# A change to a kernel

A Trainium2 kernel in raw Bass. Each change is traced through the code before it is run; then its result is given, and at the end why.

## The inputs

From the reference program:

~~~python
D_MODEL = 1024
BATCH = 1
SEQ = 1024
DEPTH = 1
CHUNK = 64
HEAD_DIM = 64
N_HEADS_SB = 8
N_HEADS_FOX = 8
D_SB = N_HEADS_SB * HEAD_DIM
D_FOX = N_HEADS_FOX * HEAD_DIM
D_FF = 4 * D_MODEL
Q_BLOCK = 128
N_IN = 3 * D_SB + 3 * D_FOX + N_HEADS_FOX
N_MOD = 6
EPS = 1e-6
kernel_name = "hybrid_stickbreak_forgetting_adaln_block"
_drawn_inputs = setup_inputs
def setup_inputs(seed: int = 0) -> dict:
    key = jax.random.key(seed)
    ks = jax.random.split(key, 20)
    f32 = jnp.float32
    nrm = lambda k, shape, s: (jax.random.normal(k, shape, f32) * s)
    D = D_MODEL
    return {
        "x": nrm(ks[0], (BATCH, SEQ, D), 1.0),
        "c": nrm(ks[1], (BATCH, D), 1.0),
        "w_ada": nrm(ks[2], (DEPTH, D, N_MOD * D), 0.2 * D ** -0.5),
        "b_ada": nrm(ks[3], (DEPTH, N_MOD * D), 0.02),
        "g_mix": 1.0 + nrm(ks[4], (DEPTH, D), 0.02),
        "w_in": nrm(ks[5], (DEPTH, D, N_IN), D ** -0.5),
        "b_f": 3.0 + nrm(ks[6], (DEPTH, N_HEADS_FOX), 0.5),
        "w_gate": nrm(ks[7], (DEPTH, D, 2 * D), D ** -0.5),
        "b_gate": nrm(ks[8], (DEPTH, 2 * D), 0.02),
        "w_out_sb": nrm(ks[9], (DEPTH, D_SB, D), D_SB ** -0.5),
        "w_out_fox": nrm(ks[10], (DEPTH, D_FOX, D), D_FOX ** -0.5),
        "w_o": nrm(ks[11], (DEPTH, D, D), D ** -0.5),
        "g_mlp": 1.0 + nrm(ks[12], (DEPTH, D), 0.02),
        "w_ff1": nrm(ks[13], (DEPTH, D, D_FF), D ** -0.5),
        "b_ff1": nrm(ks[14], (DEPTH, D_FF), 0.02),
        "w_ff2": nrm(ks[15], (DEPTH, D_FF, D), D_FF ** -0.5),
        "b_ff2": nrm(ks[16], (DEPTH, D), 0.02),
        "g_final": 1.0 + nrm(ks[17], (D,), 0.02),
    }
def setup_inputs(seed=0):
    import zlib
    import numpy as np
    out = dict(_drawn_inputs(seed))
    spreads = {}
    factors = {'g_mix': 8.0,
     'b_f': 5.929,
     'b_gate': 21.994,
     'g_mlp': 8.0,
     'b_ff1': 8.0,
     'b_ff2': 200.0,
     'g_final': 24.266}
    for name, (base, spread) in spreads.items():
        noise = np.random.default_rng([zlib.crc32(name.encode()), seed]).standard_normal(out[name].shape)
        drawn = base * np.exp(spread * noise) if base else spread * noise
        out[name] = __import__('jax').numpy.asarray(drawn.astype(out[name].dtype))
    for name, factor in factors.items():
        out[name] = (out[name] * factor).astype(out[name].dtype)
    return out
~~~

## The kernel

This version passes the check below. Parts that the changes do not touch are left out, as marked.

~~~python
from contextlib import ExitStack
import concourse.bass as bass
from concourse import mybir
P = 128
D = 1024
T = 1024
KT = D // P
HALF = 512
HEADS = 8
DH = 64
D_MIX = HEADS * DH
D_FF = 4 * D
N_MOD = 6
QB = T // P
PAIRS = HEADS // 2
UNITS = 2 * QB
EPS = 1e-6
SCALE = DH ** -0.5
# ... lines 19 to 30 left out
DONE_MERGE = DONE_F + 2 * PAIRS * DONE_ITER
# ... lines 32 to 34 left out
FREE_MERGE = FREE_F + 2 * PAIRS * FREE_ITER
# ... lines 36 to 39 left out
START = 1
USE_MERGE = (2 * 2 * PAIRS, 3 * 2 * PAIRS)
# ... lines 42 to 54 left out
STEPS = UNITS + 3
def build_block(nc, x, c, w_ada, b_ada, g_mix, w_in, b_f, w_gate, b_gate, w_out_sb, w_out_fox,
# ... lines 57 to 60 left out
    ada_t, in_t, gate_t, wo_t, ff1_t = map(tiles_of, (w_ada, w_in, w_gate, w_o, w_ff1))
# ... lines 62 to 67 left out
    KB = 1024
# ... lines 69 to 73 left out
    o_split = [at(f"o_{s}", R1 + n * 32 * KB, [P, KT, T], F32R) for n, s in enumerate(("hi", "lo"))]
    h2 = [at(f"h2_{s}", R1 + n * 32 * KB, [P, KT, T], F32R) for n, s in enumerate(("hi", "lo"))]
    ada_first = at("ada_first", R1, [P, 2 * KT, D], F32)
    y_nat = at("y_nat", R1, [P, QB, D], F32)
    gain_row = at("gain_row", R1 + 32 * KB, [P, D], F32)
    x_in = at("x_in", R2, [P, KT, T], F32)
    x_scaled = at("x_scaled", R2, [P, KT, T], F32)
    sq_a = at("sq_a", R2 + 32 * KB, [P, 2, D], F32)
# ... lines 82 to 99 left out
    mixed = at("mixed", R3, [P, KT, T], F32)
# ... lines 101 to 104 left out
    ada = at("ada", R5, [P, 2, D], F32)
    ada_sum = at("ada_sum", R5 + 8 * KB, [P, D], F32)
# ... lines 107 to 135 left out
    g_sc = [small(f"g_sc{n}", [P, KT], F32) for n in range(2)]
    gt_b = small("gt_b", [P, KT], F32)
    w_f_raw = small("w_f_raw", [P, KT, HEADS], F32)
    w_f_hi = small("w_f_hi", [P, KT, HEADS], F32R)
    w_f_lo = small("w_f_lo", [P, KT, HEADS], F32R)
    eps_col = small("eps_col", [P, 1], F32)
    rms = [small(f"rms{n}", [P, QB], F32) for n in range(3)]
    rstd = [small(f"rstd{n}", [P, QB], F32) for n in range(3)]
    bf_col = small("bf_col", [HEADS, 1], F32)
    neg_max = small("neg_max", [P, 2], F32)
    row_sum = small("row_sum", [P, 2], F32)
    inv_sum = small("inv_sum", [P, 2], F32)
    with ExitStack() as ctx:
        ps = ctx.enter_context(nc.psum_tensor("ps", [P, 8, HALF], F32))
        scores = [ps[:, 2 * s:2 * s + 2, :].rearrange("p a b -> p (a b)") for s in range(2)]
        sem = lambda name: ctx.enter_context(nc.semaphore(name))
        consts_made = sem("consts_made")
        identity_made = sem("identity_made")
        small_loaded = sem("small_loaded")
# ... lines 155 to 161 stand in the diff
        x_turned, x_kept_act, x_kept_dve, x_saved = (sem(n) for n in ("x_turned", "x_kept_act", "x_kept_dve", "x_saved"))
        squared, sq_summed, stats_done, root_done, rstd_made = (
            sem(n) for n in ("squared", "sq_summed", "stats_done", "root_done", "rstd_made"))
        normed, h_hi, h_ready = sem("normed"), sem("h_hi"), sem("h_ready")
        w_loaded = [sem(f"w_loaded{b}") for b in range(2)]
        hi_split = [sem(f"hi_split{b}") for b in range(2)]
        w_split = [sem(f"w_split{b}") for b in range(2)]
        f_w_loaded, f_w_split = sem("f_w_loaded"), sem("f_w_split")
        dense_done, dense_free = sem("dense_done"), sem("dense_free")
        f_step_dve, f_step_act, f_stored, f_loaded, f_ones = (
            sem(n) for n in ("f_step_dve", "f_step_act", "f_stored", "f_loaded", "f_ones"))
        v_copied, k_hi_done, q_hi_done = sem("v_copied"), sem("k_hi_done"), sem("q_hi_done")
        scores_ready, scores_used = sem("scores_ready"), sem("scores_used")
        scanned, max_ready, inv_ready, probs_ready = (sem(n) for n in ("scanned", "max_ready", "inv_ready", "probs_ready"))
        tp_done, tp_hi, tp_free = sem("tp_done"), sem("tp_hi"), sem("tp_free")
        av_done, av_folded, av_free = sem("av_done"), sem("av_folded"), sem("av_free")
        gate_done, gate_copied = sem("gate_done"), sem("gate_copied")
        gate_saved = [sem(f"gate_saved{b}") for b in range(2)]
        gate_back = [sem(f"gate_back{b}") for b in range(2)]
        o_hi_done, o_ready = sem("o_hi_done"), sem("o_ready")
        gate_on, merge_mul, merge_sum, merge_hi = (sem(n) for n in ("gate_on", "merge_mul", "merge_sum", "merge_hi"))
        x_back = [sem(f"x_back{b}") for b in range(2)]
        act_free, hid_hi, relu_squared, hid_ready = (sem(n) for n in ("act_free", "hid_hi", "relu_squared", "hid_ready"))
        gain_loaded, y_turned, y_kept, out_saved = (sem(n) for n in ("gain_loaded", "y_turned", "y_kept", "out_saved"))
        y_scaled = [sem(f"y_scaled{b}") for b in range(2)]
        block = ctx.enter_context(nc.Block())
        @block.sync
        def _(sp):
            for t in range(KT):
                sp.dma_start(x_in[:, t, :], x_rows[t]).then_inc(x_loaded[t], 16)
            for r, v in ((COL_GMIX, g_mix), (COL_GMLP, g_mlp), (COL_BGATE, b_gate), (COL_BFF1, b_ff1),
                         (COL_C, c), (COL_GFIN, g_final.rearrange("(l d) -> l d", l=1)), (COL_BFF2, b_ff2)):
                src = rows_of(v)
                sp.dma_start(pack1[r:r + src.shape[0], :], src).then_inc(small_loaded, 16)
# ... lines 196 to 204 stand in the diff
            def load_w(b, use, parts):
                sp.wait_ge(w_split[b], START + 2 * use)
                for hf in (1, 0):
                    sp.dma_start(w_raw[b][:, 4 * hf:4 * hf + 4, :], parts[hf]).then_inc(w_loaded[b], 16)
            halves = lambda w, col: [w[:, 0:4, bass.ds(col, P)], w[:, 4:8, bass.ds(col, P)]]
            def pair_loads(G, k_col, q_col, v_col, fox):
                load_w(0, 2 * G, halves(in_t, q_col))
                load_w(1, 3 * G, halves(in_t, k_col))
# ... lines 213 to 218 stand in the diff
                    sp.wait_ge(scores_ready, UNITS * G)
                    for h in range(2):
# ... lines 221 to 232 stand in the diff
                    load_ada(G + 2, 7)
                load_w(1, 3 * G + 2, halves(gate_t, 2 * P * G + P))
            with sp.Fori(0, PAIRS) as G:
                pair_loads(G, D_MIX + P * G, P * G, 2 * D_MIX + P * G, False)
            with sp.Fori(PAIRS, 2 * PAIRS) as G:
                at_g = 3 * D_MIX - P * PAIRS + P * G
                pair_loads(G, at_g + D_MIX, at_g, at_g + 2 * D_MIX, True)
            for n in range(KT):
                load_w(n % 2, USE_MERGE[n % 2] + n // 2, [osb_t[:, :, P * n:P * n + P], ofx_t[:, :, P * n:P * n + P]])
            with sp.Fori(0, KT // 2) as n:
                for b in range(2):
                    load_w(b, USE_WO[b] + n, halves(wo_t, 2 * P * n + P * b))
            with sp.Fori(0, FF_CHUNKS) as ch:
                with sp.Fori(0, KT // 2) as n:
                    for b in range(2):
                        load_w(b, USE_FF[b] + KT * ch + n, halves(ff1_t, D * ch + 2 * P * n + P * b))
                with sp.Fori(0, KT // 2) as n:
                    for b in range(2):
                        col = 2 * P * n + P * b
                        load_w(b, USE_FF[b] + KT * ch + KT // 2 + n,
                               [ff2_t[:, bass.ds(KT * ch + 4 * hf, 4), bass.ds(col, P)] for hf in range(2)])
            scaled_by = [0, 0]
            for t in OUT_ORDER:
                by = int(t in SCALED_BY_ACT[0] + SCALED_BY_ACT[1])
                scaled_by[by] += 1
                sp.wait_ge(y_scaled[by], scaled_by[by])
                sp.dma_start(out_rows[t], y_nat[:, t, :]).then_inc(out_saved, 16)
            sp.wait_ge(out_saved, 16 * QB)
        @block.gpsimd
        def _(pool):
# ... lines 263 to 277 left out
            def split(b, use):
                one = ones[:, :].unsqueeze(1).broadcast_to([P, 4, P])
                pool.wait_ge(w_loaded[b], 32 * use + 32)
                for hf in range(2):
# ... lines 282 to 286 left out
                    nc.gpsimd.tensor_tensor(lo, raw, hi.bitcast(F32), ALU.subtract).then_inc(w_split[b], 1)
# ... lines 288 to 292 left out
            nc.gpsimd.tensor_tensor(w_f_lo[:, :, :], w_f_raw[:, :, :], w_f_hi[:, :, :].bitcast(F32),
                                    ALU.subtract).then_inc(f_w_split, 1)
            for k in range(1, KT // 2):
# ... lines 296 to 298 left out
                nc.gpsimd.tensor_tensor(ada_first[:, KT, :], ada_first[:, KT, :], ada_first[:, KT + k, :],
# ... lines 300 to 302 left out
            with pool.Fori(0, 2 * PAIRS) as G:
# ... lines 304 to 310 left out
                pool.wait_ge(gate_done, START + 4 * G + 2)
                split(1, 3 * G + 2)
                pool.wait_ge(gate_done, START + 4 * G + 4)
                split(1, 3 * G + 3)
            with pool.Fori(1, KT // 2) as n:
# ... lines 316 to 318 left out
            with pool.Fori(0, KT // 2) as n:
# ... lines 320 to 322 left out
            with pool.Fori(0, FF_CHUNKS * KT) as n:
# ... lines 324 to 327 left out
        def _(pe):
            pe.sem_inc(gate_done, START)
# ... lines 330 to 383 left out
                    mm = pe.transpose(ps[:, 2 * (t % 2) + k // 4, P * (k % 4):P * (k % 4) + P],
                                      x_in[:, t, P * k:P * k + P], ident[:, :])
                    if k % 4 == 3:
                        mm.then_inc(x_turned, 1)
            pe.wait_ge(small_loaded, 16 * 9)
            pe.transpose(ps[:, 6, 0:PACK1], pack1[:, :], ident[0:PACK1, 0:PACK1])
            pe.transpose(ps[:, 6, PACK1:PACK1 + PACK2], pack2[:, :], ident[0:PACK2, 0:PACK2]).then_inc(pack_turned, 1)
            spread_rstd(0, range(QB))
            pe.wait_ge(cols_made, 1)
            ada_total(KT)
            pe.wait_ge(mod_made, 1)
            ada_total(ADA_FIRST)
            pe.wait_ge(f_w_split, 2)
            for k in range(KT):
                pe.wait_ge(h_ready, k + 1)
                for hf in range(2):
                    mm = three(ps[0:HEADS, 2 + hf, :], None, k, h1, halves[hf], k == 0, k == KT - 1, (w_f_hi, w_f_lo))
                    if k == KT - 1:
                        mm.then_inc(dense_done, 1)
            def queries(G):
                pe.wait_ge(scores_used, START + UNITS * G)
                dense(0, 2 * G, h1, 0)
            def attend(G, fox, last=False):
                pe.wait_ge(dense_free, FREE_F + FREE_ITER * G)
                dense(1, 3 * G, h1, 2)
                pe.wait_ge(av_free, START + QB * G)
                pe.wait_ge(gate_copied, START + 4 * G)
                pe.wait_ge(mod_made, 2)
                dense(0, 2 * G + 1, h1, 6)
                def turn(idx, blocks, src):
                    if idx == 0:
                        pe.wait_ge(tp_free, START + TP_ITER * G)
                    else:
                        pe.wait_ge(tp_free, START + TP_ITER * G + idx - 1)
                    for n, blk in enumerate(blocks):
                        mm = pe.transpose(ps[:, 4 + idx % 2, P * n:P * n + P], src[:, P * blk:P * blk + P], ident[:, :])
                    mm.then_inc(tp_done, 1)
                def turn_values():
                    pe.wait_ge(v_copied, 2 * G + 2)
                    for idx in range(V_CHUNKS):
                        turn(idx, range(4 * idx, 4 * idx + 4), vT)
                def score(u):
                    h, i = divmod(u, QB)
                    if u < 2:
                        pe.wait_ge(dense_free, FREE_F + FREE_ITER * (G + 1))
                        if fox and u == 0:
                            pe.wait_ge(f_loaded, 64 * (G - PAIRS + 1))
# ... lines 431 to 434 left out
                    for c0 in range(0, n, HALF):
# ... lines 436 to 438 left out
                        if fox:
                            pe.matmul(dst, q_f[h][:, qs], k_f[h][:, ks], start=False, stop=False)
                        if c0 + HALF >= n:
                            pe.matmul(scores[u % 2][:, n - P:n], ident_b[:, :], mask_b[int(fox)][:, :],
# ... lines 443 to 450 left out
                def values(u):
                    h, i = divmod(u, QB)
                    pe.wait_ge(tp_free, START + TP_ITER * G + chunks_of(u)[-1] + 1)
                    pe.wait_ge(av_free, START + QB * G + u // 2)
                    if u == 1 and not fox:
                        pe.wait_ge(mod_made, G + 3)
                    for kb in range(i + 1):
                        q0 = P if kb == i else 0
                        for s in range(2):
                            mm = pe.matmul(ps[:, 6, q0:2 * P], v_st[:, kb, h, :, :].rearrange("p a d -> p (a d)"),
                                           wT[s][:, kb, q0:2 * P], start=(kb == 0 and s == 0), stop=(kb == i and s == 1))
                    mm.then_inc(av_done, 1)
                def gate_step(n):
                    tile, hf, quarter = n // 8, n // 4 % 2, n % 4
                    if n == 0:
                        pe.wait_ge(v_copied, 2 * G + 2)
                    elif quarter == 0:
                        pe.wait_ge(gate_copied, START + 4 * G + n // 4)
                    if quarter % 2 == 0:
                        pe.wait_ge(w_split[1], START + 2 * (3 * G + 1 + tile) + quarter // 2 + 1)
                    for k in (2 * quarter, 2 * quarter + 1):
                        mm = three(ps[:, 7, :], 1, k, h1, halves[hf], k == 0, k == KT - 1)
                    if k == KT - 1:
                        mm.then_inc(gate_done, 1)
                def gates_at(s):
                    for n, at_step in enumerate(GATE_STEPS):
                        if at_step == s:
                            gate_step(n)
                for s in range(STEPS):
                    if s == STEPS - 1 and not last:
                        queries(G + 1)
                    if s < UNITS:
                        score(s)
                    if s == 1:
                        turn_values()
                    if s == 2 and not fox:
                        ada_total(ADA_FIRST + KT * (G + 1))
                    if s in GATES_FIRST:
                        gates_at(s)
                    if s >= 3 and s % 2 == 0:
                        values(s - 3)
                    if 2 <= s < UNITS + 2:
                        turn_probs(s - 2)
                    if s not in GATES_FIRST:
                        gates_at(s)
            queries(0)
            with pe.Fori(0, PAIRS) as G:
                attend(G, False)
            with pe.Fori(PAIRS, 2 * PAIRS - 1) as G:
                attend(G, True)
            attend(2 * PAIRS - 1, True, last=True)
            pe.wait_ge(scores_used, START + 2 * PAIRS * UNITS)
            pe.wait_ge(tp_free, START + 2 * PAIRS * TP_ITER)
            pe.wait_ge(av_free, START + 2 * PAIRS * QB)
            pe.wait_ge(gate_copied, START + 8 * PAIRS)
            with pe.Fori(0, KT // 2) as n:
                for b in range(2):
                    pe.wait_ge(dense_free, FREE_MERGE - 2 + 2 * (2 * n + b))
                    for k in range(KT):
                        if k % 4 == 0:
                            pe.wait_ge(w_split[b], START + 2 * (USE_MERGE[b] + n) + k // 4 + 1)
                        pe.wait_ge(o_ready, k + 1)
                        for hf in range(2):
                            mm = three(ps[:, 4 * b + 2 * (k // 4) + hf, :], b, k, o_split, halves[hf],
                                       k % 4 == 0, k % 4 == 3)
                            if k % 4 == 3:
                                mm.then_inc(dense_done, 1)
            merged_ready = lambda k: (dense_free, FREE_MERGE + 2 * k + 2)
            def wo_tile(n, b):
                pe.wait_ge(dense_free, FREE_WO - 2 + 2 * (2 * n + b))
                dense(b, USE_WO[b] + n, merged, 2 * b, ready=merged_ready)
            with pe.Fori(0, KT // 2 - 1) as n:
                for b in range(2):
# ... lines 524 to 558 left out
            with pe.Fori(1, KT // 2) as n:
                ff1_pair(0, n)
            with pe.Fori(0, KT // 2) as n:
                for b in range(2):
                    ff2_tile(0, n, b)
            with pe.Fori(1, FF_CHUNKS - 1) as ch:
                with pe.Fori(0, KT // 2) as n:
                    ff1_pair(ch, n)
                with pe.Fori(0, KT // 2) as n:
# ... lines 568 to 570 left out
            with pe.Fori(0, KT // 2) as n:
# ... lines 572 to 584 left out
            with pe.Fori(1, KT // 2 - 1) as n:
# ... lines 586 to 601 left out
        def _(act):
# ... lines 603 to 606 left out
            A = nc.scalar.activation
            halves = [slice(0, HALF), slice(HALF, T)]
            carrier = act.alloc_register("wait_carrier")
            carried = [0]
            def carry():
                carried[0] ^= 1
                act.reg_mov(carrier, carried[0])
            def norm_hi(which, k, tmp, h):
                act.wait_ge(normed, KT * which + k + 1)
                A(h[0][:, k, :], tmp, ACT.Identity,
                  bias=mod[:, 3 * KT * which + k:3 * KT * which + k + 1]).then_inc(h_hi, 1)
            act.wait_ge(consts_made, 6)
            for t in range(QB):
                act.wait_ge(x_loaded[t], 16)
                if t >= 2:
                    act.wait_ge(x_squared, t - 1)
                A(sq_a[:, t % 2, :], x_in[:, t, :], ACT.Square, accum_out=rms[0][:, t:t + 1]).then_inc(x_squared, 1)
                act.wait_ge(x_turned, 2 * t + 1)
                A(xT[:, 0:KT // 2, P * t:P * t + P], ps[:, 2 * (t % 2), :].rearrange("p (k t) -> p k t", t=P),
                  ACT.Copy).then_inc(x_kept_act, 1)
            act.wait_ge(x_squared, QB)
# ... lines 628 to 634 stand in the diff
            act.wait_ge(x_kept_dve, QB)
            act.dma_start(xT_dram.rearrange("k p t -> p k t"), xT[:, :, :]).then_inc(x_saved, 16)
            act.wait_ge(mod_made, 2)
            for k in range(KT):
                norm_hi(0, k, x_scaled[:, k, :], h1)
            act.wait_ge(dense_done, DONE_F)
            A(f_abs[:, :], ps[0:HEADS, 2:4, :].rearrange("p a b -> p (a b)"), ACT.Abs,
              bias=bf_col[:, 0:1]).then_inc(f_step_act, 1)
            act.wait_ge(f_step_act, 1)
            A(f_abs[:, :], f_abs[:, :], ACT.Exp, scale=-1.0).then_inc(f_step_act, 1)
            act.wait_ge(f_step_act, 2)
# ... lines 646 to 652 stand in the diff
                    for h in range(2):
                        rows = slice(DH * h, DH * h + DH)
                        for to in range(2):
                            last = A(q_hi[h][DH * to:DH * to + DH, halves[hf]], ps[rows, hf, :], ACT.Copy, scale=SCALE)
                    last.then_inc(q_hi_done, 1)
                for hf in range(2):
                    act.wait_ge(dense_done, done + 2 + hf + 1)
                    A(k_st[0][0:DH, halves[hf]], ps[0:DH, 2 + hf, :], ACT.Copy)
                    A(k_st[1][DH:P, halves[hf]], ps[DH:P, 2 + hf, :], ACT.Copy).then_inc(k_hi_done, 1)
                for hf in range(2):
                    act.wait_ge(dense_done, done + 4 + hf + 1)
                    act.wait_ge(gate_saved[hf], 16 * START + 32 * G)
                    A(vT[:, halves[hf]], ps[:, 6 + hf, :], ACT.Copy).then_inc(v_copied, 1)
                def values_hi():
                    for idx in range(V_CHUNKS):
                        act.wait_ge(tp_done, TP_ITER * G + idx + 1)
                        A(v_st[:, 4 * idx:4 * idx + 4, :, 0, :],
                          ps[:, 4 + idx, :].rearrange("p (b h d) -> p b h d", h=2, d=DH), ACT.Copy).then_inc(tp_hi, 1)
                def gate_out(q):
                    act.wait_ge(gate_done, START + 4 * G + q + 1)
                    act.wait_ge(gate_saved[q % 2], 16 * START + 16 * (2 * G + q // 2))
                    A(gate_st[:, q % 2, :], ps[:, 7, :], ACT.Copy).then_inc(gate_copied, 1)
# ... lines 675 to 678 left out
                def fold_values(u):
# ... lines 680 to 682 left out
                    act.wait_ge(av_free, START + QB * G + u // 2)
                    A(fold[own, :], ps[other, 6, 0:2 * P], ACT.Copy).then_inc(av_folded, 1)
                def weights_hi(u):
                    i = u % QB
                    if i % 2 == 0:
                        act.wait_ge(av_done, START + QB * G + u // 2)
                    q0 = P * (i % 2)
                    for n, idx in enumerate(chunks_of(u)):
                        nb = min(4, i + 1 - 4 * n)
                        act.wait_ge(tp_done, TP_ITER * G + idx + 1)
                        A(wT[0][:, 4 * n:4 * n + nb, q0:q0 + P],
                          ps[:, 4 + idx % 2, 0:P * nb].rearrange("p (b q) -> p b q", q=P), ACT.Copy).then_inc(tp_hi, 1)
                def scores_out(u):
                    n = P * (u % QB + 1)
                    act.wait_ge(scores_ready, UNITS * G + u + 1)
                    if u >= 2:
                        act.wait_ge(tp_done, TP_ITER * G + chunks_of(u - 2)[-1] + 1)
                    z = scores[u % 2][:, 0:n]
                    if fox:
                        act.wait_ge(max_ready, UNITS * (G - PAIRS) + u + 1)
                        A(prob[:, u % 2, 0:n], z, ACT.Exp, bias=neg_max[:, u % 2:u % 2 + 1],
                          accum_out=row_sum[:, u % 2:u % 2 + 1]).then_inc(scores_used, 1)
                    else:
# ... lines 706 to 711 stand in the diff
                        if s == GATE_STEPS[4 * q + 3] + 1:
                            gate_out(q)
                    if s == 1:
                        values_hi()
                    if s >= 3 and s % 2 == 0:
                        fold_values(s - 3)
                    if 2 <= s < UNITS + 2:
                        weights_hi(s - 2)
                    if s < UNITS:
                        scores_out(s)
# ... lines 722 to 733 stand in the diff
            def gates_back(tile, b):
                act.dma_start(gates[:, b, :, :], both_mixers[bass.ds(tile, 1)].rearrange("a p m t -> (a p) m t")
                              ).then_inc(gate_back[b], 16)
            def merge_pair(n, last):
                for b in range(2):
                    act.wait_ge(gate_back[b], 16 * n + 16)
                    carry()
                    for m in range(2):
                        A(gates[:, b, m, :], gates[:, b, m, :], ACT.Sigmoid,
                          bias=cols[:, bass.ds(COL_BGATE + KT * m + 2 * n + b, 1)]).then_inc(gate_on, 1)
                    if not (last and b == 1):
                        act.wait_ge(dense_free, FREE_MERGE + 2 * (2 * n + b))
                        if b == 0:
                            gates_back(2 * n + 1, 1)
                        else:
                            gates_back(2 * n + 2, 0)
                    for hf in range(2):
                        act.wait_ge(merge_sum, 4 * n + 2 * b + hf + 1)
                        carry()
                        A(merged[0][:, bass.ds(2 * n + b, 1), halves[hf]].rearrange("p a t -> p (a t)"),
                          gates[:, b, 0, halves[hf]], ACT.Copy).then_inc(merge_hi, 1)
            act.wait_ge(dense_free, FREE_MERGE)
            gates_back(0, 0)
            with act.Fori(0, KT // 2 - 1) as n:
                merge_pair(n, False)
            merge_pair(KT // 2 - 1, True)
            def root(which, hf):
                act.wait_ge(stats_done, 2 * which - 1 + hf)
                A(rms[which][:, 4 * hf:4 * hf + 4], ps[:, 0, 4 * hf:4 * hf + 4], ACT.Sqrt, bias=eps_col[:, 0:1],
                  scale=1.0 / D).then_inc(root_done, 1)
            def square(n):
                if n >= 2:
                    act.wait_ge(sq_summed, n - 1)
                A(sq_b[:, n % 2, :], res[:, n // 2, halves[n % 2]], ACT.Square).then_inc(squared, 1)
# ... lines 768 to 779 left out
            for k in range(KT):
                norm_hi(1, k, norm_b[:, k % 2, :], h2)
                A(res[:, k, :], res[:, k, :], ACT.Identity, bias=gt_b[:, k:k + 1]).then_inc(act_free, 1)
            with act.Fori(0, FF_CHUNKS) as ch:
                with act.Fori(0, KT) as n:
                    for hf in range(2):
# ... lines 786 to 788 left out
                        A(relu[:, hf, :], ps[:, bass.ds(2 * (n % 2) + hf, 1), :].rearrange("p a t -> p (a t)"), ACT.Relu,
# ... lines 790 to 792 left out
                        A(hid[0][:, bass.ds(n, 1), halves[hf]].rearrange("p a t -> p (a t)"), relu[:, hf, :],
# ... lines 794 to 797 left out
            def last_square(n, b, hf):
                act.wait_ge(dense_free, FREE_LAST + 4 * n + 2 * b + hf + 1)
                act.wait_ge(sq_summed, 2 * KT + 4 * n + 2 * b + hf - 1)
                A(sq_b[:, hf, :], y_st[:, b, halves[hf]], ACT.Square).then_inc(squared, 1)
            with act.Fori(0, KT // 2 - 1) as n:
# ... lines 803 to 807 left out
            for hf in range(2):
# ... lines 809 to 812 left out
                for t in SCALED_BY_ACT[hf]:
                    A(y_nat[:, t, :], y_nat[:, t, :], ACT.Copy, scale=rstd[2][:, t:t + 1]).then_inc(y_scaled[1], 1)
        @block.vector
        def _(dve):
            dve.sem_inc(av_free, START)
# ... lines 818 to 820 left out
            V = nc.vector
# ... lines 822 to 849 left out
            def invert(which, before, tiles):
                dve.wait_ge(root_done, before + 1)
                V.reciprocal(rstd[which][:, tiles], rms[which][:, tiles]).then_inc(rstd_made, 1)
                dve.wait_ge(rstd_made, before + 1)
            def diagonals(which, diag, tiles):
                for t in tiles:
                    V.tensor_scalar(diag[:, t, :], ident[:, :], rstd[which][:, t:t + 1], None, ALU.mult).then_inc(diag_made, 1)
            def rest(which, k, tmp, h):
                dve.wait_ge(h_hi, KT * which + k + 1)
                V.scalar_tensor_tensor(out=h[1][:, k, :], in0=tmp, scalar=mod[:, 3 * KT * which + k:3 * KT * which + k + 1],
                                       in1=h[0][:, k, :].bitcast(F32), op0=ALU.add, op1=ALU.subtract).then_inc(h_ready, 1)
            for t in range(QB):
                dve.wait_ge(x_turned, 2 * t + 2)
                V.tensor_copy(xT[:, KT // 2:KT, P * t:P * t + P], ps[:, 2 * (t % 2) + 1, :].rearrange("p (k t) -> p k t", t=P)
                              ).then_inc(x_kept_dve, 1)
            dve.wait_ge(pack_turned, 1)
            V.tensor_copy(cols[:, :], ps[:, 6, 0:PACK1 + PACK2]).then_inc(cols_made, 1)
            dve.wait_ge(cols_made, 1)
            for k in range(KT):
# ... lines 869 to 875 stand in the diff
            V.scalar_tensor_tensor(out=g_sc[0][:, :], in0=mod[:, KT:2 * KT], scalar=1.0, in1=cols[:, COL_GMIX:COL_GMIX + KT],
                                   op0=ALU.add, op1=ALU.mult).then_inc(mod_derived, 1)
            dve.wait_ge(mod_derived, 1)
            dve.wait_ge(rstd_spread, 1)
            dve.wait_ge(x_kept_act, QB)
            def x_scale(k):
# ... lines 882 to 888 stand in the diff
            shift_add(4, KT)
            shift_add(5, KT + 1)
            x_scale(3)
            dve.wait_ge(ada_part, KT // 2 - 1)
            dve.wait_ge(ada_used, KT + 2)
            V.tensor_tensor(ada_sum[:, :], ada_sum[:, :], ada_first[:, KT, :], ALU.add).then_inc(ada_used, 1)
            shift_add(6, KT + 3)
            shift_add(7, KT + 4)
            for k in range(4, KT - 1):
                x_scale(k)
            mod_cols(0, order=1)
            dve.wait_ge(mod_made, 2)
            rest(0, 0, x_scaled[:, 0, :], h1)
            x_scale(KT - 1)
            for k in range(1, KT):
                rest(0, k, x_scaled[:, k, :], h1)
            fl = ps[0:HEADS, 2:4, :].rearrange("p a b -> p (a b)")
            dve.wait_ge(f_step_act, 1)
            V.tensor_scalar(f_log[:, 0:HALF], fl[:, 0:HALF], bf_col[:, 0:1], 0.0, ALU.add, ALU.min).then_inc(dense_free, 1)
            V.tensor_scalar(f_log[:, HALF:T], fl[:, HALF:T], bf_col[:, 0:1], 0.0, ALU.add, ALU.min).then_inc(dense_free, 1)
            dve.wait_ge(dense_free, FREE_F)
            dve.wait_ge(f_step_act, 3)
            V.tensor_tensor(f_log[:, :], f_log[:, :], f_abs[:, :], ALU.subtract).then_inc(f_step_dve, 1)
            dve.wait_ge(f_step_dve, 1)
            V.tensor_tensor_scan(f_cum[:, :], f_log[:, :], ones[0:HEADS, 0:1].to_broadcast([HEADS, T]), 0.0,
                                 ALU.add, ALU.mult).then_inc(f_step_dve, 1)
            dve.wait_ge(f_step_dve, 2)
            part = f_cum
            for n in range(3):
                V.tensor_copy(f_parts[:, n, :], part[:, :]).then_inc(f_step_dve, 1)
                dve.wait_ge(f_step_dve, 3 + 2 * n)
                if n == 2:
                    break
# ... lines 922 to 928 stand in the diff
                for hf in range(2):
                    dve.wait_ge(q_hi_done, 2 * G + hf + 1)
                    for h in range(2):
                        own = slice(DH * h, DH * h + DH)
                        for to in range(2):
                            last = V.scalar_tensor_tensor(
                                out=q_lo[h][DH * to:DH * to + DH, halves[hf]], in0=ps[own, hf, :], scalar=SCALE,
                                in1=q_hi[h][own, halves[hf]].bitcast(F32), op0=ALU.mult, op1=ALU.subtract)
                    last.then_inc(dense_free, 1)
                for hf in range(2):
                    dve.wait_ge(k_hi_done, 2 * G + hf + 1)
                    for h in range(2):
                        own, other = slice(DH * h, DH * h + DH), slice(DH * (1 - h), DH * (1 - h) + DH)
                        last = V.tensor_tensor(k_st[h][other, halves[hf]], ps[own, 2 + hf, :],
                                               k_st[h][own, halves[hf]].bitcast(F32), ALU.subtract)
                    last.then_inc(dense_free, 1)
                if not fox:
                    for k in range(4, KT):
                        ada_step(G + 2, k)
                def values_lo():
                    for idx in range(V_CHUNKS):
                        dve.wait_ge(tp_hi, TP_ITER * G + idx + 1)
                        V.tensor_tensor(v_st[:, 4 * idx:4 * idx + 4, :, 1, :],
                                        ps[:, 4 + idx, :].rearrange("p (b h d) -> p b h d", h=2, d=DH),
                                        v_st[:, 4 * idx:4 * idx + 4, :, 0, :].bitcast(F32), ALU.subtract).then_inc(tp_free, 1)
                    if not fox:
                        dve.wait_ge(f_stored, 16)
                        dve.wait_ge(x_saved, 16)
                def add_values(u):
# ... lines 958 to 961 left out
                    V.tensor_tensor(mixed[own, bass.ds(G, 1), q0:q0 + 2 * P].rearrange("p a t -> p (a t)"),
                                    ps[own, 6, 0:2 * P], fold[own, :], ALU.add).then_inc(av_free, 1)
                def weights_lo(u):
                    i = u % QB
                    q0 = P * (i % 2)
                    for n, idx in enumerate(chunks_of(u)):
                        nb = min(4, i + 1 - 4 * n)
                        dve.wait_ge(tp_hi, TP_ITER * G + idx + 1)
                        V.tensor_tensor(wT[1][:, 4 * n:4 * n + nb, q0:q0 + P],
                                        ps[:, 4 + idx % 2, 0:P * nb].rearrange("p (b q) -> p b q", q=P),
                                        wT[0][:, 4 * n:4 * n + nb, q0:q0 + P].bitcast(F32),
                                        ALU.subtract).then_inc(tp_free, 1)
# ... lines 974 to 978 left out
                def finish_weights(u):
                    n = P * (u % QB + 1)
                    dve.wait_ge(scores_used, START + UNITS * G + u + 1)
                    pr = prob[:, u % 2, 0:n]
                    if fox:
                        V.reciprocal(inv_sum[:, u % 2:u % 2 + 1], row_sum[:, u % 2:u % 2 + 1]).then_inc(inv_ready, 1)
                        dve.wait_ge(inv_ready, UNITS * (G - PAIRS) + u + 1)
                        V.tensor_scalar(pr, pr, inv_sum[:, u % 2:u % 2 + 1], None, ALU.mult).then_inc(probs_ready, 1)
                    else:
                        sv = surv[:, u % 2, 0:n]
                        V.tensor_tensor_scan(sv[:, ::-1], sv[:, ::-1], ones[:, 0:1].to_broadcast([P, n]), 1.0, ALU.mult,
                                             ALU.mult).then_inc(scanned, 1)
                        dve.wait_ge(scanned, UNITS * G + u + 1)
                        V.tensor_tensor(pr[:, 0:n - 1], pr[:, 0:n - 1], sv[:, 1:n], ALU.mult).then_inc(probs_ready, 1)
                for s in range(STEPS):
                    if fox and s < UNITS:
                        row_max(s)
                    if s == 1:
# ... lines 997 to 1002 stand in the diff
                        weights_lo(s - 2)
                    if s < UNITS:
                        finish_weights(s)
            with dve.Fori(0, PAIRS) as G:
                attend(G, False)
            dve.wait_ge(mod_made, N_MOD)
            for h in range(2):
                V.memset(q_f[h][:, :], -1.0).then_inc(f_ones, 1)
                V.memset(k_f[h][:, :], 1.0).then_inc(f_ones, 1)
            V.scalar_tensor_tensor(out=g_sc[1][:, :], in0=mod[:, 4 * KT:5 * KT], scalar=1.0, in1=cols[:, COL_GMLP:COL_GMLP + KT],
# ... lines 1013 to 1024 stand in the diff
                        step = 4 * n + 2 * b + hf
                        sb, fox = (gates[:, b, m, halves[hf]] for m in range(2))
                        for m, g in enumerate((sb, fox)):
                            dve.wait_ge(gate_on, 4 * n + 2 * b + m + 1)
                            dve.wait_ge(dense_done, DONE_MERGE + 8 * n + 4 * b + 2 * m + hf + 1)
                            V.tensor_tensor(g, ps[:, 4 * b + 2 * m + hf, :], g, ALU.mult).then_inc(merge_mul, 1)
                        dve.wait_ge(merge_mul, 2 * step + 2)
                        V.tensor_tensor(sb, sb, fox, ALU.add).then_inc(merge_sum, 1)
                        dve.wait_ge(merge_hi, step + 1)
                        V.tensor_tensor(merged[1][:, bass.ds(2 * n + b, 1), halves[hf]].rearrange("p a t -> p (a t)"), sb,
                                        merged[0][:, bass.ds(2 * n + b, 1), halves[hf]].rearrange("p a t -> p (a t)").bitcast(F32),
                                        ALU.subtract).then_inc(dense_free, 1)
            def join(k, hf):
                dve.wait_ge(dense_done, DONE_WO + 2 * k + hf + 1)
                dve.wait_ge(x_back[hf], 16 * k + 16)
                V.scalar_tensor_tensor(out=res[:, k, halves[hf]], in0=ps[:, 2 * (k % 2) + hf, :],
                                       scalar=mod[:, 2 * KT + k:2 * KT + k + 1], in1=x_again[:, hf, :],
                                       op0=ALU.mult, op1=ALU.add).then_inc(dense_free, 1)
# ... lines 1043 to 1065 left out
            def hidden(ch):
                with dve.Fori(0, KT) as n:
                    for hf in range(2):
# ... lines 1069 to 1073 left out
                        V.tensor_tensor(hid[1][:, bass.ds(n, 1), halves[hf]].rearrange("p a t -> p (a t)"), relu_sq[:, hf, :],
                                        hid[0][:, bass.ds(n, 1), halves[hf]].rearrange("p a t -> p (a t)").bitcast(F32),
                                        ALU.subtract).then_inc(hid_ready, 1)
# ... lines 1077 to 1085 left out
            with dve.Fori(0, FF_CHUNKS - 1) as ch:
                hidden(ch)
                with dve.Fori(0, KT // 2) as n:
# ... lines 1089 to 1118 left out
            with dve.Fori(1, KT // 2 - 1) as n:
# ... lines 1120 to 1152 left out
~~~

## The check

Each version is built for the chip and then run in the instruction-level simulator with its race detector on. The run must end, and the outputs must be finite and agree with the reference within bounds. A version can fail by a data race, a semaphore race, a deadlock, NaN or inf, wrong values, a read of memory that it has not written, or a refusal by the build. The simulator fills memory that was never written with NaN and refuses most reads of bytes that still belong to an earlier tile.

## Change 1, to the kernel above

~~~diff
--- before.py
+++ after.py
@@ -155,7 +155,7 @@
         x_loaded = [sem(f"x_loaded{t}") for t in range(QB)]
         x_squared, diag_made, rstd_spread = sem("x_squared"), sem("diag_made"), sem("rstd_spread")
         ada_times_c, ada_part = sem("ada_times_c"), sem("ada_part")
-        ada_in = [sem(f"ada_in{j}") for j in range(KT)]
+        ada_in = [sem(f"ada_in{j}") for j in range(2 * KT)]
         pack_turned, cols_made = sem("pack_turned"), sem("cols_made")
         ada_loaded = [sem(f"ada_loaded{b}") for b in range(2)]
         ada_used, ada_summed, mod_made, mod_derived = (sem(n) for n in ("ada_used", "ada_summed", "mod_made", "mod_derived"))
@@ -196,9 +196,9 @@
             sp.dma_start(pack2[:, :], rows_of(b_ada)).then_inc(small_loaded, 16)
             sp.dma_start(bf_col[:, :], b_f.rearrange("l h -> h l")).then_inc(small_loaded, 16)
             sp.dma_start(w_f_raw[:, :, :], in_t[:, :, 6 * D_MIX:6 * D_MIX + HEADS]).then_inc(f_w_loaded, 16)
-            for j in range(KT):
-                m, k = 1 - 2 * j // KT, 2 * j % KT
-                sp.dma_start(ada_first[:, 2 * j:2 * j + 2, :], ada_t[:, k:k + 2, D * m:D * m + D]).then_inc(ada_in[j], 16)
+            for j in range(2 * KT):
+                m, k = 1 - j // KT, j % KT
+                sp.dma_start(ada_first[:, j, :], ada_t[:, k, D * m:D * m + D]).then_inc(ada_in[j], 16)
             def load_ada(m, k):
                 sp.wait_ge(ada_used, ADA_FIRST + KT * (m - 2) + k - 1)
                 sp.dma_start(ada[:, k % 2, :], ada_t[:, k, bass.ds(D * m, D)]).then_inc(ada_loaded[k % 2], 16)
@@ -213,6 +213,12 @@
                 if not fox:
                     load_ada(G + 2, 0)
                     load_ada(G + 2, 1)
+                load_w(0, 2 * G + 1, halves(in_t, v_col))
+                if not fox:
+                    load_ada(G + 2, 2)
+                    load_ada(G + 2, 3)
+                    load_ada(G + 2, 4)
+                    load_ada(G + 2, 5)
                 else:
                     sp.wait_ge(f_stored, 16)
                     sp.wait_ge(f_ones, 4)
@@ -221,12 +227,6 @@
                         src = fparts_dram[bass.ds(2 * (G - PAIRS) + h, 1)].rearrange("a r t -> (a r) t")
                         sp.dma_start(q_f[h][0:3, :], src).then_inc(f_loaded, 16)
                         sp.dma_start(k_f[h][3:6, :], src).then_inc(f_loaded, 16)
-                load_w(0, 2 * G + 1, halves(in_t, v_col))
-                if not fox:
-                    load_ada(G + 2, 2)
-                    load_ada(G + 2, 3)
-                    load_ada(G + 2, 4)
-                    load_ada(G + 2, 5)
                 load_w(1, 3 * G + 1, halves(gate_t, 2 * P * G))
                 if not fox:
                     load_ada(G + 2, 6)
@@ -628,7 +628,7 @@
             A(rms[0][:, :], rms[0][:, :], ACT.Sqrt, bias=eps_col[:, 0:1], scale=1.0 / D).then_inc(root_done, 1)
             act.wait_ge(cols_made, 1)
             for k in range(KT // 2):
-                act.wait_ge(ada_in[KT // 2 + k // 2], 16)
+                act.wait_ge(ada_in[KT + k], 16)
                 A(ada_first[:, KT + k, :], ada_first[:, KT + k, :], ACT.Copy, scale=cols[:, COL_C + k:COL_C + k + 1]
                   ).then_inc(ada_times_c, 1)
             act.wait_ge(x_kept_act, QB)
@@ -646,7 +646,10 @@
             A(f_abs[:, :], f_abs[:, :], ACT.Ln, bias=ones[0:HEADS, 0:1]).then_inc(f_step_act, 1)
             act.wait_ge(f_step_dve, 7)
             act.dma_start(fparts_dram, f_parts[:, :, :]).then_inc(f_stored, 16)
-            def attend(G, fox):
+            def outputs_hi(k):
+                act.wait_ge(av_free, START + QB * (k + 1))
+                A(o_split[0][:, k, :], mixed[:, k, :], ACT.Copy).then_inc(o_hi_done, 1)
+            def attend(G, fox, last=False):
                 done = DONE_F + DONE_ITER * G
                 for hf in range(2):
                     act.wait_ge(dense_done, done + hf + 1)
@@ -706,6 +709,10 @@
                         A(prob[:, u % 2, 0:n], z, ACT.Sigmoid)
                         A(surv[:, u % 2, 0:n], z, ACT.Sigmoid, scale=-1.0).then_inc(scores_used, 1)
                 for s in range(STEPS):
+                    if s == STEPS - 1 and last:
+                        act.wait_ge(gate_done, START + 8 * PAIRS)
+                        outputs_hi(0)
+                        outputs_hi(1)
                     for q in range(4):
                         if s == GATE_STEPS[4 * q + 3] + 2:
                             gate_store(q)
@@ -722,12 +729,11 @@
                 gate_store(3)
             with act.Fori(0, PAIRS) as G:
                 attend(G, False)
-            with act.Fori(PAIRS, 2 * PAIRS) as G:
+            with act.Fori(PAIRS, 2 * PAIRS - 1) as G:
                 attend(G, True)
-            act.wait_ge(gate_done, START + 8 * PAIRS)
-            for k in range(KT):
-                act.wait_ge(av_free, START + QB * (k + 1))
-                A(o_split[0][:, k, :], mixed[:, k, :], ACT.Copy).then_inc(o_hi_done, 1)
+            attend(2 * PAIRS - 1, True, last=True)
+            for k in range(2, KT):
+                outputs_hi(k)
             for b in range(2):
                 act.wait_ge(gate_saved[b], 16 * START + 16 * 4 * 2 * PAIRS // 2)
             both_mixers = gates_dram.rearrange("(m k) p t -> k p m t", m=2)
@@ -869,7 +875,7 @@
                 if k == 2:
                     invert(0, 0, slice(0, QB))
                     diagonals(0, diag_a, range(QB))
-                dve.wait_ge(ada_in[k // 2], 16)
+                dve.wait_ge(ada_in[k], 16)
                 ada_add(k, ada_first[:, k, :], k, k == 0)
             mod_cols(1, order=0)
             dve.wait_ge(mod_made, 1)
@@ -882,7 +888,7 @@
                 V.scalar_tensor_tensor(out=x_scaled[:, k, :], in0=xT[:, k, :], scalar=g_sc[0][:, k:k + 1], in1=spread,
                                        op0=ALU.mult, op1=ALU.mult).then_inc(normed, 1)
             def shift_add(k, before):
-                dve.wait_ge(ada_in[KT // 2 + k // 2], 16)
+                dve.wait_ge(ada_in[KT + k], 16)
                 ada_add(k, ada_first[:, KT + k, :], before, k == KT // 2)
             for k in range(3):
                 x_scale(k)
@@ -922,7 +928,11 @@
                 V.tensor_tensor(f_rest[:, :], part[:, :], f_parts[:, n, :], ALU.subtract).then_inc(f_step_dve, 1)
                 dve.wait_ge(f_step_dve, 4 + 2 * n)
                 part = f_rest
-            def attend(G, fox):
+            def outputs_lo(k):
+                dve.wait_ge(o_hi_done, k + 1)
+                V.tensor_tensor(o_split[1][:, k, :], mixed[:, k, :], o_split[0][:, k, :].bitcast(F32),
+                                ALU.subtract).then_inc(o_ready, 1)
+            def attend(G, fox, last=False):
                 if not fox:
                     for k in range(4):
                         ada_step(G + 2, k)
@@ -997,6 +1007,8 @@
                         values_lo()
                     if s == 2 and not fox:
                         mod_cols(G + 2)
+                    if s == STEPS - 1 and last:
+                        outputs_lo(0)
                     if s >= 3 and s % 2 == 0:
                         add_values(s - 3)
                     if 2 <= s < UNITS + 2:
@@ -1013,12 +1025,11 @@
                                    op0=ALU.add, op1=ALU.mult).then_inc(mod_derived, 1)
             V.tensor_tensor(gt_b[:, :], mod[:, 5 * KT:6 * KT], cols[:, COL_BFF2:COL_BFF2 + KT], ALU.mult).then_inc(mod_derived, 1)
             dve.wait_ge(mod_derived, 3)
-            with dve.Fori(PAIRS, 2 * PAIRS) as G:
+            with dve.Fori(PAIRS, 2 * PAIRS - 1) as G:
                 attend(G, True)
-            for k in range(KT):
-                dve.wait_ge(o_hi_done, k + 1)
-                V.tensor_tensor(o_split[1][:, k, :], mixed[:, k, :], o_split[0][:, k, :].bitcast(F32),
-                                ALU.subtract).then_inc(o_ready, 1)
+            attend(2 * PAIRS - 1, True, last=True)
+            for k in range(1, KT):
+                outputs_lo(k)
             with dve.Fori(0, KT // 2) as n:
                 for b in range(2):
                     for hf in range(2):
~~~

### Trace

1. Hunks in order.
 - `ada_in` grows from 8 to 16 semaphores.
 - SP loads `ada_first` one slot per DMA, 16 in all.
 - In `pair_loads`, the v-weight load moves ahead of the f loads for fox pairs. The non-fox ada loads follow it.
 - ACT waits on `ada_in[KT + k]`.
 - ACT gets `outputs_hi(k)` and `attend(..., last)`. At s = STEPS-1 it runs `outputs_hi(0)` and `outputs_hi(1)`. The ACT fox loop is cut to `2 * PAIRS - 1`, with a peeled last pair and then `outputs_hi` for k = 2..7.
 - DVE waits on `ada_in[k]` and `ada_in[KT + k]`.
 - DVE gets `outputs_lo(k)`, with k = 0 at s = STEPS-1 of the peeled pair and k = 1..7 after it.

2. The map of the `ada_first` loads. The old j = 0 has m = 1, k = 0 and fills slots 0,1. The old j = 3 has k = 6 and fills slots 6,7. The old j = 4 has m = 1 - 8//8 = 0, k = 0 and fills slots 8,9. In the new code, j = 0 gives m = 1, k = 0; j = 7 gives m = 1, k = 7; j = 8 gives m = 0, k = 0; j = 15 gives m = 0, k = 7. The contents of every slot are the same. Source and destination are both [P, D], so the shapes agree.

3. Is each slot waited on by its reader? DVE reads slot k for k = 0..7 after `ada_in[k]`. ACT reads slots 8..11 after `ada_in[8 + k]`. `shift_add(4)` to `shift_add(7)` read slots 12..15 after `ada_in[12..15]`. GpSimd adds slots 9..11 into slot 8. Its wait is in lines 296-298, left out; `ada_times_c`, incremented by ACT per product, is the counter available for it. Each of the sixteen semaphores has one DMA of 16 and a wait for 16, so no two transfers share a count. No printed line keeps the old indexing.

4. Semaphore budget. The printed declarations add up to roughly 110 to 125 with the eight more. The Trainium skill's overview gives 256 per NeuronCore. There is room.

5. SP order, non-fox. Before: ada 0,1; v; ada 2..5; gate. After: the same. The `else` now belongs to the second `if not fox`, so the f loads still run for fox only.

6. SP order, fox, G = 4. `load_w(0, 9)` waits `w_split[0]` at 1 + 18 = 19, meaning the split of use 8 is complete and the raw buffer is free. That split is of the q weights, loaded earlier in the same iteration, and needs only `dense(0, 7)` of pair 3. Could the move close a cycle? Formerly v stood behind `f_ones >= 4` and `scores_ready >= 64`; now it stands behind less. The f loads then wait `f_stored`, `f_ones` and `scores_ready >= 64`, which ACT's store ahead of the pairs, DVE's memsets and pair 3 supply; from pair 4 these need only the q weights, which SP loads ahead of these waits. The PE takes v in `dense(0, 2 * G + 1)` before `score(0)` waits `f_loaded` at 64. The first gate load comes after the f loads in both versions. For G = 7, `scores_ready >= 112` is again only earlier pairs. There is no cycle.

7. Do the f loads keep their guards? `scores_ready` at UNITS*G is still directly ahead of them, so the PE has finished reading the previous `q_f` and `k_f`. `w_raw[0]` is a separate destination guarded by its own split count. Nothing removed was a guard of the v load.

8. The peeled pair passes G = 7 as a Python integer. The PE already calls `attend(2 * PAIRS - 1, True, last=True)` this way, and `merge_pair(KT // 2 - 1, True)` uses `bass.ds` with integers on ACT, through DRAM too. Counts: `scores_used` 1 + 112 + u + 1, `max_ready` 16*3 + u + 1, `gate_saved` 16 + 32*7; all equal what the loop gave on its last trip. Fori(4, 7) plus one is four trips.

9. `o_split` at R1 covers 64 KiB. Who still reads there when ACT writes at s = 18? `act.wait_ge(gate_done, START + 8 * PAIRS)` waits for 33. Each pair gives four increments, so 33 is the last gate group of pair 7. The line placing h1 is left out. For the last pair `queries(G + 1)` is skipped, and k and v are dense calls before the step loop. The skill's TensorE page says matmuls complete in program order, so 33 covers every h1 read. DVE's early reads in `rest` precede `h_ready`, which the PE waited on before using h1. WAR is closed.

10. Can that wait hang ACT? It now precedes `gate_out`, `fold_values(15)` and the rest of s = 18. `GATE_STEPS` is left out. The trailing `gate_store(3)` after the loop, beside `GATE_STEPS[4 * q + 3] + 2`, fits `GATE_STEPS[15]` = 17: the store would fall at 19, outside range(19), and `gate_out(3)` at 18. The PE then issues the last gate step at s = 17. What must it have from ACT? `gate_step(12)` needs `gate_copied` START + 28 + 3, that is `gate_out(2)`, at `GATE_STEPS[11] + 1`. This is stuck only if `GATE_STEPS[11]` were also 17, bunching at least five of the sixteen steps there, and nothing printed suggests it. `turn_probs(15)` at s = 17 takes `tp_free` from DVE's `weights_lo` at s ≤ 17, fed by ACT's `weights_hi` at s ≤ 17. `values(15)` is at PE s = 18, and in-order PE reaches gate step 15 without it if that step is at 17.

11. DVE at s = 18: `outputs_lo(0)` waits `o_hi_done >= 1` ahead of `add_values(15)`. ACT's `outputs_hi(0)` needs `av_free >= 9` and `gate_done` 33. `av_free` gets eight per pair, so 9 was reached at the end of pair 0 and 17 for `outputs_hi(1)` at the end of pair 1. Neither needs DVE's s = 18. DVE finished `weights_lo(15)` at s = 17, so the PE can move. ACT then does `gate_out(3)` and `fold_values(15)`, whose `av_free` need is 1 + 56 + 7 = 64, given by `add_values(13)` at s = 16. DVE's last add gives 65. The circle stays open.

12. Data of the early outputs. `mixed[:, 0]` and `mixed[:, 1]` belong to pairs 0 and 1; pair 7 writes only slot 7. DVE reads `mixed[:, 0]` and `o_split[0][:, 0]` after ACT's increment, which also carries the h1 release for the lo half. `outputs_hi(7)` waits 65, hence the final add. After the peeled pair, k = 2..7 on ACT and 1..7 on DVE, each once: `o_hi_done` and `o_ready` both reach 8 in order. PE reads slot k after `o_ready >= k + 1`.

13. Engine legality: `outputs_hi` is an activation Copy and `outputs_lo` a tensor_tensor, the old operands in SBUF. There is no new PSUM access.

14. Weighing. The riskiest new access is ACT's write over R1 at s = 18, closed by `act.wait_ge(gate_done, START + 8 * PAIRS)`. The residual risk is the unseen `GATE_STEPS` and the unseen GpSimd wait. The forecast is a clean run.

Verdict before the run: it passes the check (chance of passing: 88 in 100).

### Result

The version deadlocked.

~~~text
DeadlockException: Deadlock detected!
simulate(): machine quiescent with 7 timeline(s) still parked — deadlock:
  Core 0: DVE waits for ACT, ACT waits for PE, PE waits for DVE.
  The program has branches, so an instruction said to be still to come may never run.
  Core 0: DVE is stuck at I-7090 (TensorTensor, kernel.py:933): o_hi_done (Sem188) is 0 and must be >= 1. ACT I-5558 (Activation, kernel.py:651) would add 1, but comes 1 instruction after I-5557, where ACT is stuck; 11 more instructions would add to it.
  Core 0: ACT is stuck at I-5557 (EventSemaphore, just before kernel.py:651): gate_done (Sem182) is 5 and must be >= 33. PE I-1502 (Matmult, kernel.py:335) adds 1 on each pass of its loop, and PE is stuck in that loop at I-1308; 11 more instructions would add to it.
  Core 0: PE is stuck at I-1308 (RegisterAlu, just before kernel.py:333): av_free (Sem181) is 8 and must be >= 9. DVE I-6862 (TensorTensor, kernel.py:972) adds 1 on each pass of its loop, and DVE is stuck in that loop at I-7090; 23 more instructions would add to it.
  Core 0: PL is stuck at I-739 (TensorTensor, kernel.py:285): w_loaded1 (Sem153) is 128 and must be >= 160. SP I-205 (DMACopy, kernel.py:208) adds 16 on each pass of its loop, and SP is stuck in that loop at I-8407; 25 more instructions would add to it.
  Core 0: SP is stuck at I-8407 (FusedRegOps, just before kernel.py:204): ada_used (Sem136) is 21 and must be >= 22. DVE I-6717 (TensorScalarPtr, kernel.py:833) adds 1 on each pass of its loop, and DVE is stuck in that loop at I-7090; 7 more instructions would add to it.
~~~

## Trying a fix

DVE waits in `outputs_lo(0)` for `o_hi_done` 1, and ACT waits for `gate_done` 33 while it is 5 = START + 4. Thus pair 0 is at s = 18, although its loop passes no `last`. In both functions the body rebinds the new parameter: ACT has `last = A(q_hi...)`, DVE has `last = V.scalar_tensor_tensor(...)` and `last = V.tensor_tensor(...)`. An instruction object is true, so `if s == STEPS - 1 and last` holds in every pair. DVE therefore never reaches pair 0's `add_values(15)`; `av_free` stays at 8, and PE waits for 9 in pair 1. The PL and SP waits follow. The flag needs a name that the body never assigns. Renaming it on both engines keeps the early outputs; PE's `attend` never rebinds its own `last`.

~~~diff
--- before.py
+++ after.py
@@ -650,5 +650,5 @@
                 act.wait_ge(av_free, START + QB * (k + 1))
                 A(o_split[0][:, k, :], mixed[:, k, :], ACT.Copy).then_inc(o_hi_done, 1)
-            def attend(G, fox, last=False):
+            def attend(G, fox, final_pair=False):
                 done = DONE_F + DONE_ITER * G
                 for hf in range(2):
@@ -710,5 +710,5 @@
                         A(surv[:, u % 2, 0:n], z, ACT.Sigmoid, scale=-1.0).then_inc(scores_used, 1)
                 for s in range(STEPS):
-                    if s == STEPS - 1 and last:
+                    if s == STEPS - 1 and final_pair:
                         act.wait_ge(gate_done, START + 8 * PAIRS)
                         outputs_hi(0)
@@ -732,5 +732,5 @@
             with act.Fori(PAIRS, 2 * PAIRS - 1) as G:
                 attend(G, True)
-            attend(2 * PAIRS - 1, True, last=True)
+            attend(2 * PAIRS - 1, True, final_pair=True)
             for k in range(2, KT):
                 outputs_hi(k)
@@ -933,5 +933,5 @@
                 V.tensor_tensor(o_split[1][:, k, :], mixed[:, k, :], o_split[0][:, k, :].bitcast(F32),
                                 ALU.subtract).then_inc(o_ready, 1)
-            def attend(G, fox, last=False):
+            def attend(G, fox, final_pair=False):
                 if not fox:
                     for k in range(4):
@@ -1008,5 +1008,5 @@
                     if s == 2 and not fox:
                         mod_cols(G + 2)
-                    if s == STEPS - 1 and last:
+                    if s == STEPS - 1 and final_pair:
                         outputs_lo(0)
                     if s >= 3 and s % 2 == 0:
@@ -1028,5 +1028,5 @@
             with dve.Fori(PAIRS, 2 * PAIRS - 1) as G:
                 attend(G, True)
-            attend(2 * PAIRS - 1, True, last=True)
+            attend(2 * PAIRS - 1, True, final_pair=True)
             for k in range(1, KT):
                 outputs_lo(k)
~~~

Looped pairs now skip the outputs, and pair 7 alone runs them, so `o_hi_done` and `o_ready` each reach 8. In the failed run `gate_done` reached 5 with ACT parked at s = 18, so the last gate group needs nothing later from ACT; pair 7 should likewise reach 33. The early writes keep the old gate wait. The remaining risk is a race in the fox pairs, which the first run never reached, or a reader in a left-out line. A pass is likely. Chance of passing: 93 in 100.

The patched version passed the check.

The run confirms that the shared name was the fault; the patched version was not run on a chip. The patch cures it and gives up no part of the change: the early outputs stay in pair 7. No printed place needs the same mend. Some lines of these bodies are left out, so "PE's `attend` never rebinds its own `last`", and the choice of `final_pair` as a name free in the other two, rest partly on lines not shown; no printed line of PE's `attend` assigns `last`, and none of the other two assigns `final_pair`.

## Why change 1 failed

The deciding rule is Python's: a name assigned in a function's body is the same local variable as the parameter of that name. Before change 1 these assignments were harmless, because `attend` on ACT and DVE had neither such a parameter nor a test of it. The waits are real semaphore waits, and the Trainium skill's page on debugging hangs lists unsatisfiable waits as a cause, so a chip would hang too (not run).

The trace in hindsight. Steps 10 and 11 went wrong. They ran s = 18 only for G = 7 and assumed that the argument still held what the caller passed. Step 11 closes with "The circle stays open", which is true only for the final pair. Putting G = 0 through the condition shows the circle at once.

The assignments, with `last.then_inc(q_hi_done, 1)` on ACT and its DVE twins, stand between the signature and the test.

Step 8 leaned on PE's existing `last=True` call, but no printed line of PE's body assigns the name. Step 12's totals of 8 do not hold for the failing version, because the early block is also emitted in both pair loops. They hold for the patched version. Step 14 places the main risk in the write over R1 and forecasts a clean run. Step 1 took the condition at face value.

Step 4's 110 to 125 semaphores recounts to 106 in the changed version; its conclusion survives. Steps 2, 3, 6 and 7 on the loads agree with the code.

To carry over. When a change adds a parameter to an existing builder function, search its whole body for assignments to that name before trusting a later test, and evaluate the test for calls that use the default.
